# A change to a kernel

A Trainium2 kernel in Tile. Each change is traced through the code before it is run; then its result is given, and at the end why.

## The inputs

From the reference program:

~~~python
D_MODEL = 1024
BATCH = 1
SEQ = 256
DEPTH = 2
GRID_W = 64
CTX_LEN = 256
EPS = 1e-6
ROPE_BASE = 10000.0
SSM_HEADS = 16
SSM_HEAD_DIM = 64
SSM_INNER = SSM_HEADS * SSM_HEAD_DIM
SSM_GROUPS = 2
SSM_STATE = 128
SSM_CONV = 5
SSM_CHUNK = 128
SSM_CONV_DIM = SSM_INNER + 2 * SSM_GROUPS * SSM_STATE
SWA_Q_HEADS = 8
SWA_KV_HEADS = 2
SWA_HEAD_DIM = 128
SWA_WINDOW = 128
SWA_BLOCK = 128
MLA_HEADS = 8
MLA_Q_RANK = 384
MLA_KV_RANK = 256
MLA_NOPE = 128
MLA_ROPE = 64
MLA_QK = MLA_NOPE + MLA_ROPE
MLA_V = 128
MLA_Q_BLOCK = 128
N_BRANCH = 3
FFN_HIDDEN = -(-8 * D_MODEL // (3 * 256)) * 256
IN_WIDTHS = (
    SSM_CONV_DIM,
    2 * SSM_HEADS,
    SWA_KV_HEADS * SWA_HEAD_DIM,
    SWA_KV_HEADS * SWA_HEAD_DIM,
    MLA_KV_RANK,
    MLA_ROPE,
    SSM_INNER,
    SWA_Q_HEADS * SWA_HEAD_DIM,
    MLA_Q_RANK,
    N_BRANCH * D_MODEL,
)
N_KV_SPLITS = 6
KV_COLS = sum(IN_WIDTHS[:N_KV_SPLITS])
IN_COLS = sum(IN_WIDTHS)
kernel_name = 'hybrid_ssd_swa_mla_dit_block'
~~~

The reference program's inputs, by name, type and shape:

~~~text
x: float32 [1, 256, 1024]
c: float32 [1, 1024]
ctx: float32 [1, 256, 1024]
c_ctx: float32 [1024]
w_mod: float32 [2, 1024, 6144]
b_mod: float32 [2, 6144]
norm1_g: float32 [2, 1024]
norm2_g: float32 [2, 1024]
w_in: float32 [2, 1024, 7904]
ssm_conv_w: float32 [2, 5, 1536]
ssm_conv_b: float32 [2, 1536]
ssm_dt_bias: float32 [2, 2, 16]
ssm_a_log: float32 [2, 2, 16]
ssm_d: float32 [2, 16]
ssm_norm_g: float32 [2, 1024]
swa_q_norm_g: float32 [2, 128]
swa_k_norm_g: float32 [2, 128]
swa_sink: float32 [2, 8]
mla_q_lat_g: float32 [2, 384]
mla_kv_lat_g: float32 [2, 256]
w_mla_uq: float32 [2, 384, 1536]
w_mla_ukv: float32 [2, 256, 2048]
mla_q_norm_g: float32 [2, 192]
mla_k_norm_g: float32 [2, 192]
w_p_ssm: float32 [2, 1024, 1024]
w_p_swa: float32 [2, 1024, 1024]
w_p_mla: float32 [2, 1024, 1024]
w_out: float32 [2, 1024, 1024]
w_ffn_in: float32 [2, 1024, 5632]
w_ffn_out: float32 [2, 2816, 1024]
~~~

## The kernel

This version passes the check below. Parts that the changes do not touch are left out, as marked.

~~~python
import math
from contextlib import ExitStack
from itertools import chain
import numpy as np
import concourse.bass as bass
import concourse.tile as tile
from concourse import mybir
F32 = mybir.dt.float32
F32R = mybir.dt.float32r
BF16 = mybir.dt.bfloat16
AF = mybir.ActivationFunctionType
ALU = mybir.AluOpType
AX = mybir.AxisListType
PSUM = bass.MemoryType.PSUM
DRAM = bass.MemoryType.DRAM
P = 128
D = 1024
KT = 8
SEQ = 256
CTX = 256
DEPTH = 2
EPS = 1e-6
HID = 2816
HT = HID // P
NH = 8
NSSM = 16
NEG = -1.0e30
SWA_SCALE = 128 ** -0.5
MLA_SCALE = 192 ** -0.5
WB = 1024
NU = 74
NRAW = 4
NHI = 3
AHEAD = 200
LAG = 1
R = (2, 4, 6)
F_MOD = (1.5, 0.1)
F_SSM = (6.0, 6.0)
F_SWA = (((5, 0), (4, 1.3)), ((5, 0), (4, 1.3)))
F_MLA = (((1.5, 2.6), (1.5, 2.6), (1.5, 2.6), (4.6, 0)), ((1.5, 2.6), (1.5, 2.6), (1.5, 2.6), (4.6, 0)))
def weave(main, *fills):
    acc = [0.0] * len(fills)
    for x in main:
        for i, fill in enumerate(fills):
            acc[i] += x[i] if isinstance(x, tuple) else x or 0
            while acc[i] > 0:
                c = next(fill, 1e9) or 0.3
                acc[i] -= abs(c)
                if c < 0:
                    break
def drain(gen):
    for _ in gen:
        pass
class Kern:
    def __init__(self, tc, nc, d, es):
        self.tc, self.nc, self.d, self.es = tc, nc, d, es
        self.n = 0
        self.c = es.enter_context(tc.tile_pool(name="const", bufs=1))
        self.lp = es.enter_context(tc.tile_pool(name="layer", bufs=1))
        self.sm = es.enter_context(tc.tile_pool(name="small", bufs=3))
        self.w = es.enter_context(tc.tile_pool(name="wts", bufs=2))
        self.u = es.enter_context(tc.tile_pool(name="units", bufs=NU))
        self.pp = es.enter_context(tc.tile_pool(name="psum", bufs=4, space=PSUM))
        self.dr = es.enter_context(tc.tile_pool(name="scr", bufs=1, space=DRAM))
    def nm(self, s):
        self.n += 1
        return f"{s}_{self.n}"
    def U(self, dt=F32, name="u"):
        return self.u.tile([P, 512], dt, tag="u", name=self.nm(name))
    def HL(self, name, n=512):
        if n == 512:
            return self.U(F32R, name + "h"), self.U(F32R, name + "l")
        t = self.U(F32R, name)
        return t[:, 0:256], t[:, 256:512]
    def S(self, shape, tag, dt=F32, bufs=None):
        return self.sm.tile(list(shape), dt, tag=tag, name=self.nm(tag), bufs=bufs)
    def PS(self, tag):
        return self.pp.tile([P, 512], F32, tag=tag, name=self.nm(tag), bufs={"mm": 4, "s": 2, "t": 2}[tag])
    def wraw(self, src, n):
        raw = self.w.tile([P, WB], F32, tag="raw", name=self.nm("raw"), bufs=NRAW)
        self.nc.sync.dma_start(raw[:, :n], src)
        return raw
    def wsplit(self, src, n):
        nc = self.nc
        raw = self.wraw(src, n)
        hi = self.w.tile([P, WB], F32R, tag="hi", name=self.nm("hi"), bufs=NHI)
        lo = self.w.tile([P, WB], F32R, tag="lo", name=self.nm("lo"), bufs=NHI)
        with self.tc.high_priority(AHEAD):
            nc.scalar.activation(hi[:, :n], raw[:, :n], AF.Copy)
            nc.vector.tensor_tensor(lo[:, :n], raw[:, :n], hi[:, :n].bitcast(F32), ALU.subtract)
        return hi, lo
    def mm3(self, out, a, b, start, stop):
        mm = self.nc.tensor.matmul
        mm(out, a[0], b[0], start=start, stop=False)
        mm(out, a[0], b[1], start=False, stop=False)
        mm(out, a[1], b[0], start=False, stop=stop)
    def hilo(self, hi, lo, src, scale=None):
        nc = self.nc
        if scale is None:
            nc.scalar.activation(hi, src, AF.Copy)
            nc.vector.tensor_tensor(lo, src, hi.bitcast(F32), ALU.subtract)
        else:
            nc.scalar.activation(hi, src, AF.Identity, scale=scale)
            nc.vector.scalar_tensor_tensor(lo, src, scale, hi.bitcast(F32), ALU.mult, ALU.subtract)
    def rsqrt(self, out, v):
        self.nc.gpsimd.tensor_tensor(out, v, self.mhalf[:, 0 : v.free_size()], ALU.pow)
    def setup(self):
        nc, d, c = self.nc, self.d, self.c
        def load(name, shape, pool=None, dt=F32, src=None):
            t = (pool or c).tile(list(shape), dt, name="c_" + name)
            nc.scalar.dma_start(t, d[name] if src is None else src)
            return t
        self.cT = load("cT", [P, KT, 2])
        self.crowd = [self.U(name="crow") for _ in range(2)]
        for j in range(2):
            nc.scalar.dma_start(self.crowd[j][0:2, :], d["crow"][:, j * 512 : j * 512 + 512])
        self.ident = load("ident", [P, P])
        self.ones = c.tile([P, P], F32, name="ones")
        nc.gpsimd.memset(self.ones, 1.0)
        self.mhalf = c.tile([P, 32], F32, name="mhalf")
        nc.gpsimd.memset(self.mhalf, -0.5)
        th = self.S([P, KT, 2], "cth")
        self.cs = c.tile([P, KT, 2], F32, name="cs")
        nc.scalar.activation(th, self.cT, AF.Tanh, scale=0.5)
        nc.vector.scalar_tensor_tensor(self.cs, th, 1.0, self.cT, ALU.add, ALU.mult)
        nc.vector.tensor_scalar(self.cs, self.cs, 0.5, None, ALU.mult)
        for t in self.crowd:
            th = self.U(name="cth")
            nc.scalar.activation(th[0:2, :], t[0:2, :], AF.Tanh, scale=0.5)
            nc.vector.scalar_tensor_tensor(t[0:2, :], th[0:2, :], 1.0, t[0:2, :], ALU.add, ALU.mult)
            nc.vector.tensor_scalar(t[0:2, :], t[0:2, :], 0.5, None, ALU.mult)
        self.mod = [c.tile([P, 48, 2], F32, name=f"mod{l}") for l in range(DEPTH)]
        self.gm = [[c.tile([P, KT, 2], F32, name=f"gm{l}{i}") for i in range(2)] for l in range(DEPTH)]
        x = self.load_x()
        self.bmod = load("b_mod", [P, DEPTH, 48])
        self.g1 = load("g1", [P, DEPTH, KT])
        self.g2 = load("g2", [P, DEPTH, KT])
        self.triu = load("triu", [P, P])
        self.tril = load("tril", [P, P])
        self.params(0)
        return x
    def masks(self):
        nc, c = self.nc, self.c
        self.identb = c.tile([P, P], BF16, name="identb")
        nc.vector.tensor_copy(self.identb, self.ident)
        self.maskb = c.tile([P, 2, P], BF16, name="maskb")
        nc.vector.tensor_scalar(self.maskb[:, 0, :], self.tril, -NEG, NEG, ALU.mult, ALU.add)
        nc.vector.tensor_scalar(self.maskb[:, 1, :], self.triu, -NEG, NEG, ALU.mult, ALU.add)
    def mod_pe(self, l, ch):
        nc = self.nc
        ps = [self.PS("mm")[0:2, :] for _ in range(2)]
        for k in range(KT):
            raw = self.wraw(self.d["w_mod"][l, ch, k], 1024)
            for j in range(2):
                nc.tensor.matmul(ps[j], self.cs[:, k, :], raw[:, j * 512 : j * 512 + 512], start=(k == 0), stop=(k == KT - 1))
            if k < KT - 1:
                yield
        tp = self.PS("t")
        for j in range(2):
            row = self.U(name="modr")[0:2, :]
            nc.scalar.activation(row, ps[j], AF.Copy)
            for m in range(4):
                o = 2 * (4 * j + m)
                nc.tensor.transpose(tp[:, o : o + 2], row[:, m * P : (m + 1) * P], self.ident[0:2, 0:2])
        o = self.mod[l][:, ch * 8 : ch * 8 + 8, :]
        nc.vector.tensor_copy(o, tp[:, 0:16].rearrange("p (m s) -> p m s", s=2))
        self.mod_end(l, ch)
        yield
    def mod_rows(self):
        nc = self.nc
        sel = self.c.tile([P, 2, P], F32, name="sel")
        self.crow = []
        for s in range(2):
            nc.vector.tensor_copy(sel[0:2, s, :], self.ident[0:2, s : s + 1].to_broadcast([2, P]))
            for j in range(2):
                ps = self.PS("s")
                nc.tensor.matmul(ps, sel[0:2, s, :], self.crowd[j][0:2, :], start=True, stop=True)
                t = self.U(name="crow")
                nc.scalar.activation(t, ps, AF.Copy)
                self.crow.append(t)
    def mod_dve(self, l, ch):
        nc = self.nc
        for m in range(8):
            raw = [self.U(name="mraw") for _ in range(2)]
            for j in range(2):
                nc.sync.dma_start(raw[j], self.d["w_modT"][l, ch, m][:, j * 512 : j * 512 + 512])
            for s in range(2):
                o = self.mod[l][:, ch * 8 + m, s : s + 1]
                for j in range(2):
                    junk = self.S([P, 512], "junk", dt=BF16, bufs=1)
                    nc.vector.tensor_tensor_reduce(junk, raw[j], self.crow[2 * s + j], 1.0,
                                                   o if j else 0.0, ALU.mult, ALU.add, o)
                if m == 7 and s == 1:
                    self.mod_end(l, ch)
                yield 1.0
    def mod_end(self, l, ch):
        nc = self.nc
        o = self.mod[l][:, ch * 8 : ch * 8 + 8, :]
        b = self.bmod[:, l, ch * 8 : ch * 8 + 8].unsqueeze(2).to_broadcast([P, 8, 2])
        nc.vector.tensor_tensor(o, o, b, ALU.add)
        if ch in (1, 4):
            g = (self.g1 if ch == 1 else self.g2)[:, l, :].unsqueeze(2).to_broadcast([P, KT, 2])
            gm = self.gm[l][0 if ch == 1 else 1]
            nc.vector.tensor_scalar(gm, o, 1.0, None, ALU.add)
            nc.vector.tensor_tensor(gm, gm, g, ALU.mult)
        elif ch in (2, 5):
            nc.vector.tensor_scalar(o, o, 0.5, None, ALU.mult)
    def norm(self, l, which, streams, x, accs, hs, rest=None):
        nc = self.nc
        gm = self.gm[l][which]
        sh = self.mod[l][:, which * 24 : which * 24 + 8, :]
        bcs, late = {}, []
        def stats(s):
            acc = accs[s]
            st = self.PS("t")
            for j in range(2):
                nc.tensor.matmul(st[:, j : j + 1], acc[:, j * P : (j + 1) * P], self.ones[:, 0:1], start=True, stop=True)
            v = self.S([P, 2], "nv")
            nc.vector.tensor_scalar(v, st[:, 0:2], 1.0 / D, EPS, ALU.mult, ALU.add)
            bcs[s] = self.S([P, 2], "nrs")
            self.rsqrt(bcs[s], v)
        def factor(s):
            dg = self.U(name="ndg")[:, 0:256]
            for j in range(2):
                nc.vector.tensor_scalar(dg[:, j * P : (j + 1) * P], self.ident, bcs[s][:, j : j + 1], None, ALU.mult)
            bcs[s] = self.PS("t")
            nc.tensor.matmul(bcs[s][:, 0:256], self.ones, dg, start=True, stop=True)
        def part(k, s):
            if k == len(hs):
                hs.append((self.U(F32R, "hh"), self.U(F32R, "hl")))
            c = slice(s * 256, s * 256 + 256)
            t = self.U(name="nt")[:, 0:256]
            nc.vector.scalar_tensor_tensor(t, x(k, s), gm[:, k, s : s + 1], bcs[s][:, 0:256], ALU.mult, ALU.mult)
            hi, lo = hs[k][0][:, c], hs[k][1][:, c]
            nc.scalar.activation(hi, t, AF.Identity, bias=sh[:, k, s : s + 1])
            late.append((lo, t, sh[:, k, s : s + 1], hi, (k, s)))
        if rest is None:
            for s in streams:
                stats(s)
            for s in streams:
                factor(s)
            todo = [(k, s) for k in range(KT) for s in streams]
        else:
            rest[0]()
            stats(0)
            rest[1]()
            factor(0)
            todo = [(k, s) for s in streams for k in range(KT)]
        for i, ks in enumerate(todo):
            part(*ks)
            if rest and i == R[0]:
                rest[2]()
            if rest and i == R[1]:
                stats(1)
            if rest and i == R[2]:
                factor(1)
            if len(late) > 1:
                yield self.norm_lo(*late.pop(0))
        yield self.norm_lo(*late.pop(0))
    def norm_lo(self, lo, t, sh, hi, ks):
        self.nc.vector.scalar_tensor_tensor(lo, t, sh, hi.bitcast(F32), ALU.add, ALU.subtract)
        return ks
    def sq_acc(self, accs, k, s, ap):
        nc = self.nc
        if k == 0:
            if s == 0:
                self.acc = self.U(name="acc")
            accs[s] = self.acc[:, s * 256 : s * 256 + 256]
            nc.scalar.activation(accs[s], ap, AF.Square)
        else:
            sq = self.U(name="nsq")[:, 0:256]
            nc.scalar.activation(sq, ap, AF.Square)
            nc.vector.tensor_tensor(accs[s], accs[s], sq, ALU.add)
    def lin_a(self, src, act, cols):
        ps = self.PS("mm")
        n = cols.stop - cols.start
        hi, lo = self.wsplit(src, 1024)
        for k in range(KT):
            w = slice(k * P, (k + 1) * P)
            self.mm3(ps[:, :n], (hi[:, w], lo[:, w]), (act[k][0][:, cols], act[k][1][:, cols]), k == 0, k == KT - 1)
        return ps[:, :n]
    def lin_as(self, srcs, act, cols):
        n = cols.stop - cols.start
        ws = [self.wsplit(src, 1024) for src in srcs]
        pss = [self.PS("mm")[:, :n] for _ in srcs]
        for k in range(KT):
            w = slice(k * P, (k + 1) * P)
            for ps, (hi, lo) in zip(pss, ws):
                self.mm3(ps, (hi[:, w], lo[:, w]), (act[k][0][:, cols], act[k][1][:, cols]), k == 0, k == KT - 1)
        return pss
    def lin_an(self, srcs, act, norm):
        ws = [self.wsplit(src, 1024) for src in srcs]
        pss = []
        for k, s in norm:
            if not pss:
                pss = [self.PS("mm") for _ in srcs]
            w, c = slice(k * P, (k + 1) * P), slice(s * 256, s * 256 + 256)
            for ps, (hi, lo) in zip(pss, ws):
                self.mm3(ps[:, c], (hi[:, w], lo[:, w]), (act[k][0][:, c], act[k][1][:, c]), k == 0, k == KT - 1)
        return pss
    def lin_b(self, blocks, act, n, tts, whole=False):
        pss = {tt: self.PS("mm") for tt in tts}
        k0, tot = 0, sum(b[1] for b in blocks)
        for src, nk in blocks:
            hi, lo = self.wsplit(src, nk * n)
            for tt in tts:
                for k in range(nk):
                    a = act[k0 + k]
                    c = slice(tt * P, (tt + 1) * P)
                    w = slice(k * n, (k + 1) * n)
                    self.mm3(pss[tt][:, :n], (a[0][:, c], a[1][:, c]), (hi[:, w], lo[:, w]),
                             k0 + k == 0, k0 + k == tot - 1)
            k0 += nk
            if not whole:
                yield len(tts) * nk * 3 * n / 2400
        return pss
    def lin_bn(self, blocks, act, n, norm):
        ws = [(*self.wsplit(src, nk * n), nk) for src, nk in blocks[:-1]]
        pss = []
        def mm(w, i, k, s):
            for tt in (2 * s, 2 * s + 1):
                c = slice(tt * P, (tt + 1) * P)
                w_ = slice(i * n, (i + 1) * n)
                self.mm3(pss[tt][:, :n], (act[k][0][:, c], act[k][1][:, c]), (w[0][:, w_], w[1][:, w_]), k == 0, k == KT - 1)
        k1 = KT - blocks[-1][1]
        for k, s in norm:
            if not pss:
                pss = [self.PS("mm") for _ in range(4)]
# ... lines 329 to 334 left out
            if k == 3 or k == 7:
                yield 0
        w = self.wsplit(blocks[-1][0], blocks[-1][1] * n)
        for s in (0, 1):
            for k in range(k1, KT):
                mm(w, k - k1, k, s)
        return pss
    def lin_t(self, ws, act, n, tt):
        ps = self.PS("mm")
        k0, tot = 0, sum(w[1] for w in ws)
        c = slice(tt * P, (tt + 1) * P)
        for (hi, lo), nk in ws:
            for k in range(nk):
                w = slice(k * n, (k + 1) * n)
                self.mm3(ps[:, :n], (act[k0][0][:, c], act[k0][1][:, c]), (hi[:, w], lo[:, w]), k0 == 0, k0 == tot - 1)
                k0 += 1
        return ps
    def params(self, l):
        nc, d, lp = self.nc, self.d, self.lp
        def load(name, shape):
            t = lp.tile(list(shape), F32, tag="p_" + name, name=self.nm("p_" + name))
            nc.scalar.dma_start(t, d[name][l])
            return t
# ... lines 358 to 363 left out
        a = lp.tile([P, 32], F32, tag="p_a", name=self.nm("a"))
# ... lines 365 to 367 left out
        ns = lp.tile([P, 8], F32, tag="p_ns", name=self.nm("ns"))
# ... lines 369 to 371 left out
    def tables(self, l):
# ... lines 373 to 380 left out
        for i in range(2):
            g = gr[:, 2 * P + i * 64 : 2 * P + (i + 1) * 64]
            gk = lp.tile([P, 64], F32, tag=f"p_gk{i}", name=self.nm("gk"))
            nc.vector.tensor_copy(gk, g)
            p["gkr"].append(gk)
            for key, src, w, g in (("rs", ropes, P, gr[:, i * P : (i + 1) * P]), ("rm", ropem, 64, g)):
                t = lp.tile([P, 2, 2, w], F32, tag=f"p_{key}{i}", name=self.nm(key))
                nc.vector.tensor_tensor(t[:, 0], src[:, 0], g.unsqueeze(1).to_broadcast([P, 2, w]), ALU.mult)
                v = lambda ap: ap.rearrange("p (a b f) -> p a b f", a=2, b=2)
                for b in range(2):
                    for tt in range(2):
                        nc.vector.tensor_tensor(v(t[:, 1, tt])[:, :, b], v(src[:, 1, tt])[:, :, b],
                                                v(g)[:, :, 1 - b], ALU.mult)
                p[key].append(t)
# ... lines 395 to 409 left out
    def attend(self, heads, n):
        nc = self.nc
        def blocks():
            for qts, sink, vt, scale, ys, split, fill in heads:
                hd = len(ys)
                ys.append(None)
                y = self.HL("y", n) if split else self.U(name="y")
                groups = {}
                for i, (score, kts, col) in enumerate(qts):
                    last = i == len(qts) - 1
                    end = last or qts[i + 1][2] // 2 != col // 2
                    fin = (lambda hd=hd, ys=ys, y=y: ys.__setitem__(hd, y)) if last else None
                    yield score, kts, col, sink, vt, y, groups, end, split, fin, scale, fill
# ... lines 423 to 425 left out
        while True:
            lag.append(cur)
            old, cur, new = lag.pop(0), new, next(it, None)
            if not (old or cur or new or pv or any(lag)):
                return
            if old:
                pt, kts = old[0], old[1][1]
                tp = self.PS("t")
                for i in range(len(kts)):
                    nc.tensor.transpose(tp[:, i * P : (i + 1) * P], pt[:, i * P : (i + 1) * P], self.ident)
            if new:
                score, kts, sink, scale, fill = new[0], new[1], new[3], new[10], new[11]
# ... lines 438 to 449 left out
            if old:
                _, kts, col, _, vt, y, groups, end, split, fin, *_ = old[1]
                g = col // 2
                if g not in groups:
                    groups[g] = [(self.U(F32R, "pth"), self.U(F32R, "ptl")) for _ in range(len(kts) // 2)]
                for j, (ph, pl) in enumerate(groups[g]):
                    o = lambda x: x.rearrange("p (k q) -> p k q", k=2)[:, :, (col % 2) * P : (col % 2) * P + P]
                    self.hilo(o(ph), o(pl), tp[:, j * 256 : j * 256 + 256].rearrange("p (k q) -> p k q", k=2))
                if end:
                    pv.append((groups.pop(g), kts, g, vt, y, split, fin))
# ... lines 460 to 476 left out
    def attend_pv(self, pts, kts, g, vt, y, split, fin):
        O = self.PS("mm")
        for i, k in enumerate(kts):
            c = slice((i % 2) * 256, (i % 2) * 256 + 256)
            self.mm3(O[:, 0:256], vt(k), (pts[i // 2][0][:, c], pts[i // 2][1][:, c]), i == 0, i == len(kts) - 1)
        c = slice(g * 256, g * 256 + 256)
        if split:
            self.hilo(y[0][:, c], y[1][:, c], O[:, 0:256])
        else:
            self.nc.scalar.activation(y[:, c], O[:, 0:256], AF.Copy)
        if fin:
            fin()
    def ssm_inproj(self, l, h, norm):
# ... lines 490 to 499 left out
        blocks = [(d["w_ckd"][l, i], 2) for i in range(4)]
        if norm is None:
            pss = yield from self.lin_b(blocks, h, 352, tts)
        else:
            pss = yield from self.lin_bn(blocks, h, 352, norm)
        for tt in tts:
            ps = pss[tt]
# ... lines 507 to 543 left out
        ps = self.PS("t")
        f3 = lambda ap: ap.rearrange("p (t h) -> p t h", t=4)
        nc.tensor.matmul(f3(ps[:, 0:64]), self.triu, da[:, :, 0, :], start=True, stop=True)
        nc.tensor.matmul(f3(ps[:, 64:128]), self.tril, da[:, :, 1, :], start=True, stop=True)
        nc.tensor.matmul(ps[:, 128:256], self.ones, da.rearrange("p t d h -> p (t d h)"), start=True, stop=True)
        fg = self.fg = d4(0, 2)
        for i in range(2):
# ... lines 551 to 564 left out
        ps = self.PS("t")
        nc.tensor.transpose(ps[:, 0:P], fg.rearrange("p t d h -> p (t d h)"), self.ident)
        nc.vector.tensor_copy(fgT, ps[:, 0:P])
        scr = self.scr = self.dr.tile([P, P], F32, tag="scr", name=self.nm("scr"))
# ... lines 569 to 576 left out
        def first(m):
            n = cols(m).stop
            ps = self.lin_a(self.d["w_xbc"][l, m], h, cols(m))
            x, v = xv[m] = self.U(name="cx"), self.U(name="cv")
            def out():
                nc.scalar.activation(x[:, :n], ps, AF.Copy)
                nc.scalar.activation(v[:, :n], ps, AF.Identity, scale=w[:, m, 2:3], bias=p["convb"][:, m : m + 1])
            return out
        def second(m):
            n = cols(m).stop
            x, v = xv[m]
            r3 = lambda t: t[:, :n].rearrange("p (s t) -> p s t", s=n // 256)
            for j in (0, 1, 3, 4):
                i, o = slice(max(0, j - 2), 256 + min(0, j - 2)), slice(max(0, 2 - j), 256 + min(0, 2 - j))
                nc.vector.scalar_tensor_tensor(r3(v)[:, :, o], r3(x)[:, :, i], w[:, m, j : j + 1], r3(v)[:, :, o], ALU.mult, ALU.add)
            t = th[m] = self.U(name="cth")
            nc.scalar.activation(t[:, :n], v[:, :n], AF.Tanh)
        def third(m):
            n = cols(m).stop
            t, v = th.pop(m), xv[m][1]
            nc.vector.scalar_tensor_tensor(v[:, :n], t[:, :n], 1.0, v[:, :n], ALU.add, ALU.mult)
            if m >= 10:
                self.cTt[m - 10] = v
            elif m >= 8:
                self.bT[m - 8] = v
# ... lines 602 to 633 left out
    def zproj(self, l, h, tts):
        nc = self.nc
        self.z = {}
        for g in range(2):
            pss = yield from self.lin_b([(self.d["w_z"][l, g, i], 2) for i in range(4)], h, 512, tts)
            for tt in tts:
                t = self.U(name="z")
                nc.scalar.activation(t, pss[tt], AF.Tanh, scale=0.5)
                nc.vector.scalar_tensor_tensor(t, t, 1.0, pss[tt], ALU.add, ALU.mult)
                self.z[tt, g] = t
# ... lines 644 to 654 left out
        def state_x(i):
            if i < len(chains):
                g, tt, dr, _, _ = chains[i]
                xd = xds[i] = self.U(name="xd")
                nc.gpsimd.tensor_tensor(v8(xd), v8(self.xs[tt, g]), b64(self.wd[:, tt, dr, hs(g)]), ALU.mult)
# ... lines 660 to 674 left out
        def loads(i):
            if i < len(steps):
                g, tt, q = steps[i]
                eb[i] = [self.U(name="ef"), self.U(name="eb")]
                for dr in range(2):
                    r0 = tt * 32 + dr * 16 + 8 * g + 4 * q
                    nc.sync.dma_start(e3(eb[i][dr]), self.scr[r0 : r0 + 4, :].partition_broadcast(P))
# ... lines 682 to 702 left out
        def second(i):
            g, tt, q = steps[i]
            e, cb = eb[i], tile_[g, tt]
            for j in range(4):
                hh = 8 * g + 4 * q + j
                sl = e[1][:, j * P : (j + 1) * P]
                nc.vector.scalar_tensor_tensor(sl, cb[:, 1], self.dt[:, tt, 1, hh : hh + 1], sl, ALU.mult, ALU.add)
            nc.vector.tensor_tensor(e[0], e[0], e[1], ALU.mult)
# ... lines 711 to 731 left out
        def fourth(i):
            g, tt, q = steps[i]
            if q == 1:
                for u in yos.pop((g, tt)):
                    nc.gpsimd.tensor_tensor(self.xs[tt, g], self.xs[tt, g], u, ALU.add)
        def fifth(i):
            g, tt, q = steps[i]
            if q == 1:
                z = self.z[tt, g]
                nc.vector.tensor_tensor(z, z, self.xs[tt, g], ALU.mult)
                sq = self.U(name="sq")
                nc.scalar.activation(sq, z, AF.Square, accum_out=ss[:, tt, g : g + 1])
# ... lines 744 to 767 left out
    def ssm_out(self, tts):
# ... lines 769 to 782 left out
        for m in range(KT):
# ... lines 784 to 786 left out
            yh, yl = self.HL("yt", n * P)
            self.hilo(yh[:, : n * P], yl[:, : n * P], ps[:, : n * P], scale=p["ssm_ng"][:, m : m + 1])
            ys.append((yh, yl))
            yield
    def swa_kv(self, l, h):
# ... lines 792 to 797 left out
        for tt in range(4):
# ... lines 799 to 801 left out
            for j in range(2):
                nc.scalar.activation(sq[:, 0:P], pss[tt][:, j * P : (j + 1) * P], AF.Square, accum_out=ss[:, tt, j : j + 1])
            self.hilo(vh[tt // 2][:, o], vl[tt // 2][:, o], pss[tt][:, 256:512])
        v = ss.rearrange("p a b -> p (a b)")
        nc.vector.tensor_scalar(v, v, 1.0 / P, EPS, ALU.mult, ALU.add)
# ... lines 807 to 818 left out
        for g in range(2):
            ps = self.PS("t")
            for tt in range(4):
                src = (ro if tt < 2 else kr[1])[:, (tt % 2) * 256 + g * P : (tt % 2) * 256 + g * P + P]
                nc.tensor.transpose(ps[:, tt * P : (tt + 1) * P], src, self.ident)
            kh, kl = self.U(F32R, "kTh"), self.U(F32R, "kTl")
            self.hilo(kh[:, 0:256], kl[:, 0:256], ps[:, 0:256])
            self.hilo(kh[:, 256:512], kl[:, 256:512], ps[:, 256:512], scale=p["gswa"][:, 1:2])
            self.kT.append((kh, kl))
        self.vs = (vh, vl)
    def swa_q(self, l, h, g, tts):
# ... lines 830 to 855 left out
        for i in range(4):
            ps = self.PS("t")
            for tt in tts:
                nc.tensor.transpose(ps[:, tt * P : (tt + 1) * P], qr[tt][:, i * P : (i + 1) * P], self.ident)
            qh, ql = self.HL("qT", n)
            self.hilo(qh[:, 0:256], ql[:, 0:256], ps[:, 0:256])
            if n == 512:
                self.hilo(qh[:, 256:512], ql[:, 256:512], ps[:, 256:512], scale=p["gswa"][:, 0:1])
            qT.append((qh, ql))
            yield 0.2 * len(tts)
        self.qT[g] = qT
    def swa_heads(self, l, g, tts):
# ... lines 868 to 871 left out
        def vt(k):
            o = slice((k % 2) * 256 + g * P, (k % 2) * 256 + g * P + P)
            return vh[k // 2][:, o], vl[k // 2][:, o]
        def score(i, tt):
            c = slice(tt * P, (tt + 1) * P)
            def f(ps, nk):
                k0 = 0 if tt < 2 else 256
                a = (qT[i][0][:, c], qT[i][1][:, c])
                self.mm3(ps[:, :nk], a, (kh[:, k0 : k0 + nk], kl[:, k0 : k0 + nk]), True, tt >= 2)
                if tt < 2:
                    o = slice((1 - tt) * P, (1 - tt) * P + P)
                    nc.tensor.matmul(ps[:, o], self.identb, self.maskb[:, tt, :], start=False, stop=True)
            return f
        for i in range(4):
# ... lines 886 to 888 left out
    def mla_prep(self, l, h, tts):
        nc, p = self.nc, self.p
        self.ckT = []
        for j in range(2):
            ps = self.PS("t")
            for tt in range(4):
                nc.tensor.transpose(ps[:, tt * P : (tt + 1) * P], self.lat[tt][:, j * P : (j + 1) * P], self.ident)
            a, b = self.U(F32R, "ckh"), self.U(F32R, "ckl")
            self.hilo(a, b, ps, scale=p["glat"][:, 3 + j : 4 + j])
            self.ckT.append((a, b))
        kro, tmp = self.U(name="kro"), self.U(name="rt")
# ... lines 900 to 904 left out
        ps = self.PS("t")
        for tt in range(4):
            nc.tensor.transpose(ps[:, tt * P : (tt + 1) * P], kro[:, tt * P : (tt + 1) * P], self.ident)
        kh, kl = self.U(F32R, "krh"), self.U(F32R, "krl")
        self.hilo(kh, kl, ps)
        self.kr = (kh, kl)
        yield 2.6
# ... lines 912 to 927 left out
        for j in range(3):
            ps = self.PS("t")
            for tt in tts:
                nc.tensor.transpose(ps[:, tt * P : (tt + 1) * P], cq[tt][:, j * P : (j + 1) * P], self.ident)
            a, b = self.HL("cq", n * P)
            self.hilo(a[:, : n * P], b[:, : n * P], ps[:, : n * P], scale=p["glat"][:, j : j + 1])
            cqT.append((a, b))
        self.cqT = cqT
        yield 2.0
    def mla_pair(self, l, hp, tts):
        nc, p = self.nc, self.p
        n = len(tts) * P
        ws = [(self.wsplit(self.d["w_ukv"][l, hp], 1024), 2)]
        vh = [self.U(F32R, "vh") for _ in range(2)]
        vl = [self.U(F32R, "vl") for _ in range(2)]
        kr = [self.U(name="kraw") for _ in range(2)]
        ss = self.S([P, 4, 2], "ssk", bufs=1)
        for tt in range(4):
# ... lines 946 to 952 left out
            nc.scalar.activation(o3(kr[tt // 2]), pv[:, :, 0, :], AF.Copy)
            self.hilo(o3(vh[tt // 2]), o3(vl[tt // 2]), pv[:, :, 1, :])
            if tt < 3:
                yield 1.3
# ... lines 957 to 960 left out
        yield -1.3
        ws = [(self.wsplit(self.d["w_uq"][l, hp][:, 0:768], 768), 2), (self.wsplit(self.d["w_uq"][l, hp][:, 768:1152], 384), 1)]
        qr = {}
        ss = self.S([P, 4, 4], "ssq", bufs=1)
# ... lines 965 to 984 left out
        for j in range(2):
            ps = self.PS("t")
            for tt in range(4):
                nc.tensor.transpose(ps[:, tt * P : (tt + 1) * P],
                                    kr[tt // 2][:, (tt % 2) * 256 + j * P : (tt % 2) * 256 + j * P + P], self.ident)
            kh, kl = self.U(F32R, "kTh"), self.U(F32R, "kTl")
            self.hilo(kh, kl, ps, scale=p["gmla"][:, 1:2])
            kT.append((kh, kl))
            yield -0.9
# ... lines 994 to 1008 left out
        for j in range(2):
            ps = self.PS("t")
            for tt in tts:
                nc.tensor.transpose(ps[:, tt * P : (tt + 1) * P], qr[tt][:, j * P : (j + 1) * P], self.ident)
            a, b = self.HL("qT", n)
            self.hilo(a[:, :n], b[:, :n], ps[:, :n], scale=p["gmla"][:, 0:1])
            qT.append((a, b))
            yield 0.2 * nt
        for j in range(2):
            ps = self.PS("t")
            for tt in tts:
                nc.tensor.transpose(ps[:, tt * P : (tt + 1) * P], rot[tt][:, j].rearrange("p c w -> p (c w)"), self.ident)
            a = self.U(F32R, "qR")
            nc.scalar.activation(a[:, :n], ps[:, :n], AF.Copy)
# ... lines 1023 to 1026 left out
    def mla_heads(self, l, hp, tts):
# ... lines 1028 to 1030 left out
        def head(j):
            kh, kl = kT[j]
            def vt(k):
                o = slice((k % 2) * 256 + j * P, (k % 2) * 256 + j * P + P)
                return vh[k // 2][:, o], vl[k // 2][:, o]
            def score(tt):
                c = slice(tt * P, (tt + 1) * P)
                def f(ps, nk):
                    k0 = 0 if tt < 2 else 256
                    ks = slice(k0, k0 + nk)
                    self.mm3(ps[:, :nk], (qT[j][0][:, c], qT[j][1][:, c]), (kh[:, ks], kl[:, ks]), True, False)
                    nc.tensor.matmul(ps[:, :nk], qR[j][:, c], rh[:, ks], start=False, stop=False)
                    nc.tensor.matmul(ps[:, :nk], qR[j][0:64, c], rl[0:64, ks], start=False, stop=True)
                return f
            return [(score(tt), (0, 1, 2, 3) if tt < 2 else (2, 3), tt) for tt in tts], None, vt
        for j in range(2):
            yield head(j)
    def gates(self, l, b, h, cols, out):
        nc = self.nc
        n = cols.stop - cols.start
        for m in range(KT):
            ps = self.lin_a(self.d["w_g"][l, b * 8 + m], h, cols)
            if n == 512:
                t = self.U(name="gate")
                nc.scalar.activation(t, ps, AF.Tanh, scale=0.5)
                o = self.dr.tile([P, 512], F32, tag=f"gate{b}{m}", name=self.nm("gated"))
# ... lines 1057 to 1064 left out
            yield n / 100
    def fetch(self, src, name):
        if src.space != DRAM:
            return src
        t = self.U(name=name)
        self.nc.sync.dma_start(t, src)
        return t
    def branch(self, l, b, ys, gates, merged, cols):
        nc = self.nc
        n = cols.stop - cols.start
        ahead = self.lin_as([self.d["w_p"][l, b, m] for m in range(3)], ys, cols) if b == 2 else ()
        for m in range(KT):
            t = self.fetch(gates[m], "gt")
            mg = self.fetch(merged[m], "mg") if b else None
            ps = ahead[m] if m < len(ahead) else self.lin_a(self.d["w_p"][l, b, m], ys, cols)
            nc.vector.scalar_tensor_tensor(t, t, 1.0, ps, ALU.add, ALU.mult)
            if b:
                nc.gpsimd.tensor_tensor(t, t, mg, ALU.add)
            if b == 2:
                hi, lo = self.HL("mg", n)
                self.hilo(hi, lo, t)
                merged[m] = (hi, lo)
            elif n == 512:
                o = self.dr.tile([P, 512], F32, tag=f"merged{b}{m}", name=self.nm("mergedd"))
                nc.gpsimd.dma_start(o, t)
                merged[m] = o
            else:
                merged[m] = t
            yield n / 100
    def split(self, ys, cols):
        out = []
        for y in ys:
            a, b = self.HL("ys", cols.stop)
            self.hilo(a[:, cols], b[:, cols], y[:, cols])
            out.append((a, b))
        return out
    def residual(self, l, ps, ch, m, src, dst, streams, accs):
        for s in streams:
            self.nc.vector.scalar_tensor_tensor(dst(m, s), ps[:, s * 256 : s * 256 + 256], self.mod[l][:, ch * 8 + m, s : s + 1],
                                                src(m, s), ALU.mult, ALU.add)
            if accs is not None:
                self.sq_acc(accs, m, s, dst(m, s))
    def load_x(self):
        xs = []
        for k in range(KT):
            t = self.U(name="x")
            self.nc.scalar.dma_start(t, self.d["xT"][:, k, :])
            xs.append(t)
        return lambda k, s=None: xs[k] if s is None else xs[k][:, s * 256 : s * 256 + 256]
    def layer(self, l, x, accs, rest):
        nc, d = self.nc, self.d
        last = l == DEPTH - 1
        cols = slice(0, 256) if last else slice(0, 512)
        n = cols.stop
        tts = range(2) if last else range(4)
        streams = (0,) if last else (0, 1)
        h = []
        norm = self.norm(l, 0, (0, 1), x, accs, h, rest)
        if rest is None:
            drain(norm)
            norm = None
        gt, merged = [[], [], []], [None] * KT
        gates = lambda b: self.gates(l, b, h, cols, gt[b])
        branch = lambda b, ys: self.branch(l, b, ys, gt[b], merged, cols)
        if l == 0:
            self.masks()
        post = chain(self.ssm_inproj(l, h, norm), self.tables(l))
        for _ in range(5):
            next(post)
        drain(self.ssm_conv(l, h, last, post))
        drain(post)
        fill = chain(self.zproj(l, h, tts), self.swa_kv(l, h), gates(0))
        weave(self.ssm_core(l, tts, F_SSM[l]), fill)
        drain(fill)
        q = [self.swa_q(l, h, g, tts) for g in range(2)]
        out = self.ssm_out(tts)
        for _ in zip(out, q[0]):
            pass
        drain(out)
        drain(q[0])
        for _ in range(5):
            next(q[1])
        ys = self.yssm
        self.pair, self.cqT = {}, None
        mod = iter(())
        if not last:
            self.mod_rows()
            mod = chain(*[self.mod_dve(0, ch) for ch in (2, 4, 3)])
        ysw, ym = [], []
        def branch1():
            while len(ysw) < NH or ysw[-1] is None:
                yield 0.3
            yield from branch(1, self.split(ysw, cols))
        def pairs():
            while self.cqT is None:
                yield -0.1
            for hp in range(4):
                yield from self.mla_pair(l, hp, tts)
        other = chain(branch(0, ys), q[1], self.mla_prep(l, h, tts), gates(1), gates(2), branch1())
        pairs = pairs()
        def heads():
            for g in range(2):
                while g not in self.qT:
                    next(other, None)
                for x in self.swa_heads(l, g, tts):
                    yield *x, SWA_SCALE, ysw, False, (*F_SWA[l][g], F_MOD[0])
            for hp in range(4):
                while self.cqT is None:
                    next(other, None)
                while hp not in self.pair:
                    next(pairs, None)
                for x in self.mla_heads(l, hp, tts):
                    yield *x, MLA_SCALE, ym, True, (*F_MLA[l][hp], F_MOD[1])
        weave(self.attend(heads(), n), other, pairs, mod)
        drain(other)
        drain(mod)
        drain(branch(2, ym))
        mg = merged
        if l == 0:
            x = self.load_x()
        accs = {}
        ahead = self.lin_as([d["w_o"][l, m] for m in range(3)], mg, cols)
        for m in range(KT if last else KT - 2):
            ps = ahead[m] if m < 3 else self.lin_a(d["w_o"][l, m], mg, cols)
            self.residual(l, ps, 2, m, x, x, streams, accs)
            if m == 4 and not last:
                self.mod_rows()
        rest = None
        if not last:
            ms = (KT - 2, KT - 1)
            ws = [self.wsplit(d["w_o"][l, m], 1024) for m in ms]
            pss = [self.PS("mm") for _ in ms]
            def mm(i, s):
                c = slice(s * 256, s * 256 + 256)
                for k in range(KT):
                    w = slice(k * P, (k + 1) * P)
                    self.mm3(pss[i][:, c], [v[:, w] for v in ws[i]], (mg[k][0][:, c], mg[k][1][:, c]), k == 0, k == KT - 1)
            xa, acca = x, accs
            res = lambda i, s: self.residual(l, pss[i], 2, ms[i], xa, xa, (s,), acca)
            for i in range(2):
# ... lines 1205 to 1208 left out
        if not last:
            mod = chain(self.mod_dve(0, 5), *[self.mod_dve(1, ch) for ch in range(6)])
        h = []
        norm = self.norm(l, 1, streams, x, accs, h, rest)
        acts = []
        if last:
            drain(norm)
            ahead = self.lin_as([d["w_fi"][l, j] for j in range(3)], h, cols)
        else:
            ahead = self.lin_an([d["w_fi"][l, j] for j in range(3)], h, norm)
        lin = lambda j: ahead[j] if j < 3 else self.lin_a(d["w_fi"][l, j], h, cols)
        for i in range(HT):
            ps = lin(2 * i)
# ... lines 1222 to 1226 left out
            a, b = self.HL("act", n)
            self.hilo(a[:, :n], b[:, :n], t[:, :n])
            acts.append((a, b))
            for _ in range(4):
                next(mod, None)
        if not last:
            self.params(l + 1)
        xo, accs = x, None
        if l == 0:
            xl = [[self.U(name="xl") for _ in range(4)] for _ in range(2)]
            xo = lambda k, s: xl[s][k // 2][:, (k % 2) * 256 : (k % 2) * 256 + 256]
            accs = {}
        def ws(m):
            for k0, nk in ((0, 8), (8, 8), (16, 6)):
                hi, lo = self.wsplit(d["w_fo"][l, m][:, k0 * P : (k0 + nk) * P], nk * P)
                for k in range(nk):
                    yield hi[:, k * P : (k + 1) * P], lo[:, k * P : (k + 1) * P]
        def mm(ps, w, k, c):
            self.mm3(ps[:, c], w, (acts[k][0][:, c], acts[k][1][:, c]), k == 0, k == HT - 1)
        for m in range(KT if last else KT - 1):
            ps = self.PS("mm")
            for k, w in enumerate(ws(m)):
                mm(ps, w, k, cols)
            self.residual(l, ps, 5, m, x, xo, streams, accs)
            for _ in range(4):
                next(mod, None)
        if last:
            return xo, accs, None
        drain(mod)
        ps, ws = self.PS("mm"), list(ws(KT - 1))
        c = slice(0, 256), slice(256, 512)
        for k, w in enumerate(ws):
            mm(ps, w, k, c[0])
        res = lambda s: self.residual(l, ps, 5, KT - 1, x, xo, (s,), accs)
        res(0)
        part = lambda a, b: lambda: [mm(ps, ws[k], k, c[1]) for k in range(a, b)]
        return xo, accs, (part(0, 10), part(10, HT), lambda: res(1))
    def run(self):
        x = self.setup()
        accs = {}
        for k in range(KT):
            t = self.U(name="nsq")
            if k == 0:
                self.acc = t
            self.nc.scalar.activation(t, x(k), AF.Square)
            if k:
                self.nc.vector.tensor_tensor(self.acc, self.acc, t, ALU.add)
        accs = [self.acc[:, s * 256 : s * 256 + 256] for s in range(2)]
        drain(self.mod_pe(0, 1))
        drain(self.mod_pe(0, 0))
        rest = None
        for l in range(DEPTH):
            x, accs, rest = self.layer(l, x, accs, rest)
        for k in range(KT):
            self.nc.sync.dma_start(self.d["out"][:, k, :], x(k, 0))
def trace(tc, nc, d):
    with ExitStack() as es:
        Kern(tc, nc, d, es).run()
def pack(i):
    f = np.float32
    L = DEPTH
    ca = np.ascontiguousarray
    o = {}
    def part(v, *lead):
        return ca(np.moveaxis(v.reshape(*lead, -1, P), -1, -2))
    def wa(w):
        n, k, m = w.shape
        return ca(w.reshape(n, k // P, P, m // P, P).transpose(0, 3, 2, 1, 4)).reshape(n, m // P, P, -1)
    def wb(w, nk):
        n, k, m = w.shape
        return ca(w.reshape(n, k // (P * nk), nk, P, m).transpose(0, 1, 3, 2, 4)).reshape(n, k // (P * nk), P, nk * m)
    xc = np.concatenate([i["x"][0], i["ctx"][0]], axis=0)
    o["xT"] = ca(xc.T.reshape(KT, P, 512).transpose(1, 0, 2))
    o["cT"] = ca(np.stack([i["c"][0], i["c_ctx"]], axis=-1).reshape(KT, P, 2).transpose(1, 0, 2))
    o["w_mod"] = ca(i["w_mod"][0:1, :, 0 : 2 * D].reshape(1, KT, P, 2, D).transpose(0, 3, 1, 2, 4))
    o["w_modT"] = ca(i["w_mod"].transpose(0, 2, 1)).reshape(L, 6, 8, P, D)
    o["crow"] = ca(np.stack([i["c"][0], i["c_ctx"]]))
    o["b_mod"] = ca(part(i["b_mod"], L).transpose(1, 0, 2))
    o["g1"] = ca(part(i["norm1_g"], L).transpose(1, 0, 2))
    o["g2"] = ca(part(i["norm2_g"], L).transpose(1, 0, 2))
    w = i["w_in"]
    cuts = np.cumsum([0, 1536, 32, 256, 256, 256, 64, 1024, 1024, 384, 3072])
    xbc, dt, k, v, ckv, kr, z, q, cq, gt = [w[:, :, cuts[j] : cuts[j + 1]] for j in range(10)]
    o["w_xbc"] = wa(xbc)
    o["w_ckd"] = wb(np.concatenate([ckv, kr, dt], axis=-1), 2)
    o["w_kv"] = wb(np.concatenate([k, v], axis=-1), 2)
# ... lines 1313 to 1336 left out
    def rope(w):
        n = w // 4
        inv = (np.float32(10000.0) ** (-np.arange(n, dtype=f) / np.float32(n))).astype(f)
        t = np.arange(SEQ)
        ang = np.stack([(t // 64).astype(f)[:, None] * inv, (t % 64).astype(f)[:, None] * inv], axis=1)
        c, s = np.cos(ang).astype(f), np.sin(ang).astype(f)
        return np.stack([c, c], axis=2).reshape(SEQ, w), np.stack([-s, s], axis=2).reshape(SEQ, w)
# ... lines 1344 to 1351 left out
def kernel(**inputs):
    import concourse.bacc as _bacc
    from concourse.bass_utils import run_bass_kernel_spmd as _run
    arrays = pack({k: np.asarray(v) for k, v in inputs.items()})
    nc = _bacc.Bacc("TRN2", target_bir_lowering=False, num_devices=1)
    d = {k: nc.dram_tensor("in_" + k, a.shape, mybir.dt.from_np(a.dtype), kind="ExternalInput").ap() for k, a in arrays.items()}
    d["out"] = nc.dram_tensor("out_0", (P, KT, 256), F32, kind="ExternalOutput").ap()
    with tile.TileContext(nc) as tc:
        trace(tc, nc, d)
    r = _run(nc, [{"in_" + k: a for k, a in arrays.items()}], core_ids=[0])
    got = r.results[0]["out_0"]
    return np.ascontiguousarray(got.transpose(2, 1, 0).reshape(1, SEQ, D))
~~~

## The check

Each version is built for the chip and then run in the instruction-level simulator with its race detector on. The run must end, and the outputs must be finite and agree with the reference within bounds. A version can fail by a data race, a semaphore race, a deadlock, NaN or inf, wrong values, a read of memory that it has not written, or a refusal by the build. The simulator fills memory that was never written with NaN and refuses most reads of bytes that still belong to an earlier tile. Tile gives a tile its slot at its first write; tiles of one tag take their slots in the order in which the code first writes them, while other ready work may be reordered; a deadlock over slots is found when the kernel is built.

## Change 1, to the kernel above

~~~diff
--- before.py
+++ after.py
@@ -124,6 +124,9 @@
         nc.scalar.activation(th, self.cT, AF.Tanh, scale=0.5)
         nc.vector.scalar_tensor_tensor(self.cs, th, 1.0, self.cT, ALU.add, ALU.mult)
         nc.vector.tensor_scalar(self.cs, self.cs, 0.5, None, ALU.mult)
+        t = self.U(F32R, "csr")
+        self.csr = [t[:, i * 16 : i * 16 + 16].rearrange("p (k s) -> p k s", s=2) for i in range(2)]
+        self.hilo(*self.csr, self.cs)
         for t in self.crowd:
             th = self.U(name="cth")
             nc.scalar.activation(th[0:2, :], t[0:2, :], AF.Tanh, scale=0.5)
@@ -150,9 +153,10 @@
         nc = self.nc
         ps = [self.PS("mm")[0:2, :] for _ in range(2)]
         for k in range(KT):
-            raw = self.wraw(self.d["w_mod"][l, ch, k], 1024)
+            hi, lo = self.wsplit(self.d["w_mod"][l, ch, k], 1024)
             for j in range(2):
-                nc.tensor.matmul(ps[j], self.cs[:, k, :], raw[:, j * 512 : j * 512 + 512], start=(k == 0), stop=(k == KT - 1))
+                w = slice(j * 512, j * 512 + 512)
+                self.mm3(ps[j], [v[:, k, :] for v in self.csr], (hi[:, w], lo[:, w]), k == 0, k == KT - 1)
             if k < KT - 1:
                 yield
         tp = self.PS("t")
@@ -239,6 +243,8 @@
                 stats(s)
             for s in streams:
                 factor(s)
+            if l == 0:
+                yield
             todo = [(k, s) for k in range(KT) for s in streams]
         else:
             rest[0]()
@@ -1121,6 +1127,8 @@
         h = []
         norm = self.norm(l, 0, (0, 1), x, accs, h, rest)
         if rest is None:
+            next(norm)
+            drain(self.mod_pe(0, 0))
             drain(norm)
             norm = None
         gt, merged = [[], [], []], [None] * KT
@@ -1263,8 +1271,7 @@
         return xo, accs, (part(0, 10), part(10, HT), lambda: res(1))
     def run(self):
         x = self.setup()
-        accs = {}
-        for k in range(KT):
+        for k, _ in enumerate(self.mod_pe(0, 1)):
             t = self.U(name="nsq")
             if k == 0:
                 self.acc = t
@@ -1272,8 +1279,6 @@
             if k:
                 self.nc.vector.tensor_tensor(self.acc, self.acc, t, ALU.add)
         accs = [self.acc[:, s * 256 : s * 256 + 256] for s in range(2)]
-        drain(self.mod_pe(0, 1))
-        drain(self.mod_pe(0, 0))
         rest = None
         for l in range(DEPTH):
             x, accs, rest = self.layer(l, x, accs, rest)
~~~

### Trace

1. The hunks, in order.
- `setup`: adds one "u" tile `csr` (F32R), views `t[:, 0:16]` and `t[:, 16:32]` as [128, 8, 2], and fills them by `hilo` from `self.cs`.
- `mod_pe`: `wraw` becomes `wsplit` (tags "raw", "hi", "lo"), and one matmul becomes `mm3` into the "mm" tiles `ps[j]`, shape [2, 512].
- `norm`: adds a bare `yield` when `rest is None` and `l == 0`, after `stats` and `factor` (tag "t", bufs 2).
- `layer`: adds `next(norm)` and `drain(self.mod_pe(0, 0))` ahead of `drain(norm)`.
- `run`: the squares loop now runs on the yields of `mod_pe(0, 1)`.
- `run`: the two drains of `mod_pe` are removed.

2. The `csr` tile. `self.cs` is finished by `tensor_scalar(self.cs, self.cs, 0.5, ...)` on the line before. `hilo` writes hi with an `activation` Copy and lo with `tensor_tensor(lo, src, hi.bitcast(F32), subtract)`. Both inputs of that subtraction start at partition 0 and have shape [128, 8, 2]. The reads `v[:, k, :]` for k = 0..7 cover columns 0..15 and 16..31, exactly the bytes written. The tile holds one "u" slot of 74 until the last `mod_pe` matmul.

3. The new matmuls. The stationary operand is [128, 2] F32R in SBUF, the moving operand is [128, 512] F32R, and the output is [2, 512] fp32, 2048 bytes, one bank. For k = 0, `start=True` sits on the first of the three matmuls only. For k = 7, `stop=True` sits on the last. `ps[0]` and `ps[1]` are separate tiles, so neither start clears the bits of the other. The Trainium skill, in "PSUM — Partial Sum Buffer", states that a float32r matmul forces the column-group mask to 0xf and that the clear still follows the quadrants written, here partitions 0-31. Whether the build accepts two stationary F32R columns, the Trainium skill does not say. That point stays open.

4. Slots of "hi" and "lo" (NHI = 3). Trips k = 0, 1, 2 take three slots. Trip k = 3 needs the slot of k = 0, which is freed by the six matmuls of that trip. Those matmuls need only `csr` and an "mm" slot, so the rotation advances to k = 7.

5. The loop in `run`. `mod_pe` yields after k = 0..6, seven times, and once more after `mod_end`, eight in all. `enumerate` gives k = 0..7, which matches KT, so `x(0)` to `x(7)` are all squared into `self.acc`. The request for a ninth value ends the generator. The "t" tile `tp` of this call is read by `tensor_copy(o, tp[:, 0:16]...)` and needs nothing later. `mod_end(0, 1)` writes `gm[0][0]` before any `part` is traced. The name `accs` is still assigned after the loop.

6. The new yield and the other calls of `norm`. In layer 0, the second call has `rest` set under `if not last` in lines that are left out (1205 to 1208). The tuple form indexed by `rest[0]()` belongs to the `else` branch, which has no new yield. In layer 1, `l == 0` is false. The first call of layer 0 consumes the bare yield with `next(norm)`.

7. Tag "t" in layer 0, in code order, with `{"mm": 4, "s": 2, "t": 2}`.
- T0: `tp` of `mod_pe(0, 1)`, released after its copy.
- T1: `st` of `stats(0)`, released after `tensor_scalar(v, st[:, 0:2], ...)`.
- T2: `st` of `stats(1)`, released the same way.
- T3: `bcs[0] = self.PS("t")` in `factor(0)`, written by `matmul(bcs[s][:, 0:256], self.ones, dg, ...)`.
- T4: `bcs[1]` in `factor(1)`, written the same way.
- T5: `tp = self.PS("t")` of `mod_pe(0, 0)`, now traced after the yield, first written by `transpose(tp[:, o : o + 2], ...)`.

Tiles of one tag are first written in code order, so T3 and T4 hold both slots when T5 asks for one. T5 can proceed only after T3 or T4 is released.

8. When are T3 and T4 released? Their readers are the `scalar_tensor_tensor(t, x(k, s), gm[...], bcs[s][:, 0:256], ...)` lines in `part`, eight for each stream. T3 goes after `part(7, 0)` and T4 after `part(7, 1)`. These lines read `gm` of `ch = 1`, not `sh`. They do not depend on T5 through data, so the data graph alone holds no cycle.

9. What does depend on T5? `sh = self.mod[l][:, 0:8, :]` for `which = 0` is written by `tensor_copy(o, tp[:, 0:16]...)` with `ch = 0`, then by `mod_end`. It is read by `activation(hi, t, AF.Identity, bias=sh[...])` and by `norm_lo`. Each `nt` tile stays live until both have read it. The `norm_lo` calls are traced between the products on VectorE. Ready work may be reordered, so the products can be scheduled ahead of the copy from T5 and ahead of every `norm_lo`. The question is whether tag "u" allows it.

10. Order of first writes in tag "u". The code writes `modr` j = 0 and j = 1 (ScalarE copies from `ps[j]`, which do not need T5). Then `part(0, 0)` writes `nt` with the product and next writes `hh` of k = 0 for the first time with `activation(hi, t, ..., bias=sh[:, 0, 0:1])`. Then `part(0, 1)` writes a new `nt`. All three come from `self.U`, with `tag="u"`. The first write of `hh` needs `sh`, and so needs T5. Under the rule that tiles of one tag are first written in code order, the `nt` of `part(0, 1)` cannot be written before `hh` of k = 0. The same holds for every later `nt`, and `hl` of k = 0, first written in `norm_lo`, also stands in that line. Free slots do not help: the count of live "u" tiles is about 8 `x`, 2 `crowd`, 2 `modr` and 16 `nt`, far below 74, so order is the block and space is not.

11. The cycle written out. T5 needs a "t" slot. A slot needs the last read of T3, in `part(7, 0)`, or of T4, in `part(7, 1)`. Each of those products is the first write of an `nt` tile that follows `hh` of k = 0 in tag "u". The write of `hh` reads `sh`. `sh` is copied from T5. Only the product of `part(0, 0)` can run, which leaves seven reads of T3 and eight of T4 pending. In the earlier order, `drain(self.mod_pe(0, 0))` stood before `stats`, so its `tp` was read and released before T3 and T4 existed. The removed lines carried that ordering.

12. Remaining places. The "mm" tiles of `mod_pe(0, 0)` take two of four slots and are released by the `modr` copies. SBUF and PSUM totals do not grow, since every new tile uses an existing tag. The values would agree, because hi plus lo of `cs` and of the weights rebuild the fp32 product up to the dropped lo·lo term.

13. Weighing. The cycle in step 11 follows from the printed lines and from the two ordering rules for slots, and it holds on every schedule. It is a deadlock over slots, which is found when the kernel is built. A refusal of the two-column F32R stationary operand from step 3 is possible but has no printed rule behind it, and ranks below. The forecast is a deadlock at build, at the `tp` tile of `mod_pe(0, 0)`.

Verdict before the run: it deadlocks (chance of passing: 15 in 100).

### Result

The version deadlocked.

~~~text
DeadlockException: Deadlock detected!
Tile sel_8375 (needed by I-8376, InstTensorCopy from kernel.py::178) is waiting for a slot of tag 'sel' (without tag= or offset=, a tile's tag is its name) of pool 'const' (bufs=1); all of that tag's slots are held by sel_3177.
Tile hi_153_619 (needed by I-621, InstActivation from kernel.py::89) is waiting for a slot of tag 'hi' of pool 'wts' (bufs=3); all of that tag's slots are held by hi_144_529, hi_147_559, hi_150_589.
Tile p_convw_2517_10812 (needed by I-10813, InstDMACopy from kernel.py::362) is waiting for a slot of tag 'p_convw' of pool 'layer' (bufs=1); all of that tag's slots are held by p_convw_15_135.
Tile p_convb_2518_10814 (needed by I-10815, InstDMACopy from kernel.py::362) is waiting for a slot of tag 'p_convb' of pool 'layer' (bufs=1); all of that tag's slots are held by p_convb_16_137.
Tile p_rowp_2519_10816 (needed by I-10817, InstDMACopy from kernel.py::362) is waiting for a slot of tag 'p_rowp' of pool 'layer' (bufs=1); all of that tag's slots are held by p_rowp_17_139.
Tile p_ssm_ng_2520_10818 (needed by I-10819, InstDMACopy from kernel.py::362) is waiting for a slot of tag 'p_ssm_ng' of pool 'layer' (bufs=1); all of that tag's slots are held by p_ssm_ng_18_141.
Tile p_gswa_2521_10820 (needed by I-10821, InstDMACopy from kernel.py::362) is waiting for a slot of tag 'p_gswa' of pool 'layer' (bufs=1); all of that tag's slots are held by p_gswa_19_143.
Tile p_gmla_2522_10822 (needed by I-10823, InstDMACopy from kernel.py::362) is waiting for a slot of tag 'p_gmla' of pool 'layer' (bufs=1); all of that tag's slots are held by p_gmla_20_145.
Tile p_glat_2523_10824 (needed by I-10825, InstDMACopy from kernel.py::362) is waiting for a slot of tag 'p_glat' of pool 'layer' (bufs=1); all of that tag's slots are held by p_glat_21_147.
[cut]
~~~

## Trying a fix

Step 11 found the cycle. In the cut message, `hi_153_619` waits behind `hi_144_529`, `hi_147_559` and `hi_150_589`, likely the `w_ckd` blocks, whose matmuls need `h`. `tp` needs a slot outside tag "t"; tag "s" supplies one and keeps the new overlap.

~~~diff
--- before.py
+++ after.py
@@ -160,5 +160,5 @@
             if k < KT - 1:
                 yield
-        tp = self.PS("t")
+        tp = self.PS("s")
         for j in range(2):
             row = self.U(name="modr")[0:2, :]
~~~

With `tp` in tag "s", its transposes wait only for `modr`, so `sh` is finished while both `bcs` tiles stay in tag "t", and `hh` can be written. The two `tp` tiles are the first of tag "s", have its two slots and are released by their copies; PSUM does not grow. What remains open is the two-column F32R stationary operand, which the deadlock may have hidden from later build steps, and the values of the split product. Both seem the smaller risk. Chance of passing: 88 in 100.

The patched version passed the check.

The run confirms that a slot outside tag "t" for `tp` ends the deadlock; the patched version was not run on a chip. The patch cures the fault and gives up nothing of the change. "`tp` needs a slot outside tag "t"" is too strong: by the two slot rules, a yield between `stats` and `factor` also gives `tp` a "t" slot ahead of both `bcs` tiles; that version was not run. The `w_ckd` reading is a guess past left-out lines.

## Why change 1 failed

The deciding rule is the check's: tiles of one tag are first written in code order. It ties the release of both `bcs` tiles in tag "t" to an `hh` write in tag "u" that needs `tp`. Before the change both `mod_pe` calls came ahead of `stats`, so `tp` took its slot first and its release needed nothing later.

On a chip. The build stops while the instructions are being ordered, so no program exists and nothing reaches a chip.

The trace in hindsight. Step 10 decided it, and steps 7 and 11 closed the cycle; the cycle they describe holds, and the recount gives the same pending reads. The count of live "u" tiles in step 10 leaves out `csr`, `acc`, the two `ndg` tiles and the sixteen `hh` and `hl` tiles, which need not be live at that point. Even with all of them it would be about 48, still below 74, so order remains the block. Step 6 rested on left-out lines for the `rest` of the second `norm` call. Step 13 placed the stop at `tp`, which the printed message does not name; the repair supports that place.

The patched version keeps the two-column F32R stationary operand and the `mm3` form. The doubt of step 3 is therefore settled for the build, and the value claim of step 12 for the simulator, within the bounds of the check.

To carry over. When a change moves a producer in between the first write and the last read of long-lived tiles of a tag that the producer also uses, count the live tiles of that tag against its `bufs`. If they fill it, check whether their remaining readers need the moved producer, for instance through data or because they first-write tiles that stand, in another tag's code order, behind a write that needs it.
